# Transformer block: attention, retention and feed-forward with seven-product matrix multiplication

A Trainium2 kernel in Tile, and a series of changes to it. Each change is traced through the code, then its result is given.

The kernel normalizes 512 tokens and 16 meta tokens, runs attention and retention, merges them through gates, and ends with a gated feed-forward layer. Each float32 matmul operand is split into a high and a low float32r part, and the partial products, three in `feat_mm` and `tok_mm`, are accumulated in PSUM; most large products use a seven-product scheme of half-size blocks with precomputed sums. The last stage makes two passes over `NPF` = 11 blocks of `w_ffn_out`: the first loads every block and keeps the last five in SBUF, and the second reuses those five and reloads the other six. ScalarE and VectorE do the splits, VectorE and GpSimd the block sums, and the tile pools hand out slots by tag. Tile orders reads and writes of each tile, and `tc.keep_in_program_order` additionally holds chosen TensorE, VectorE and GpSimd instructions at their place in program order.

## The inputs

The reference program's inputs, by name, type and shape:

~~~text
x: float32 [1, 512, 1024]
meta_tokens: float32 [16, 1024]
w_in: float32 [1, 1024, 11264]
w_ret_out: float32 [1, 2048, 1024]
w_sb_out: float32 [1, 1024, 1024]
w_out: float32 [1, 1024, 1024]
w_ffn_in: float32 [1, 1024, 5632]
w_ffn_out: float32 [1, 2816, 1024]
norm_mix_pre: float32 [1, 1024]
norm_mix_post: float32 [1, 1024]
norm_ffn_pre: float32 [1, 1024]
norm_ffn_post: float32 [1, 1024]
~~~

## The kernel

This version passes the check below. Parts that the changes do not touch are left out, as marked.

~~~python
from contextlib import ExitStack
import numpy as np
import concourse.bass as bass
import concourse.tile as tile
from concourse import mybir
from concourse.masks import make_identity
from concourse._compat import with_exitstack
F32 = mybir.dt.float32
F32R = mybir.dt.float32r
AF = mybir.ActivationFunctionType
ALU = mybir.AluOpType
PSUM = bass.MemoryType.PSUM
P = 128
NM = 16
T = 512
L = NM + T
NT = T // P
D = 1024
KD = D // P
RH, DK, DV = 4, 256, 512
SH, DH = 16, 64
FF = 2816
NF = FF // P
O_RQ, O_RK, O_RV, O_RG = 0, 1024, 2048, 4096
O_SQ, O_SK, O_SV, O_GA, O_GB = 6144, 7168, 8192, 9216, 10240
LS = "left"
RS = "right"
# ... lines 28 to 46 left out
):
# ... lines 48 to 51 left out
    ps_p = ctx.enter_context(tc.tile_pool(name="ps_p", bufs=2, space=PSUM))
    ps_b = ctx.enter_context(tc.tile_pool(name="ps_b", bufs=2, space=PSUM))
    ps_ac = ctx.enter_context(ExitStack())
    ps_a = ps_ac.enter_context(tc.tile_pool(name="ps_a", bufs=2, space=PSUM))
    def bank_p():
        return ps_p.tile([P, 512], F32, tag="p", name="pp")
    def bank_a():
        return ps_a.tile([P, 2, 512], F32, tag="a", name="pa")
    def bank_b():
        return ps_b.tile([P, 512], F32, tag="b", name="pb")
    cst = ctx.enter_context(tc.tile_pool(name="cst", bufs=1, side=LS, reuse_waits="tile"))
    wraw = ctx.enter_context(tc.tile_pool(name="wraw", bufs=2, side=LS, reuse_waits="tile"))
    wun = ctx.enter_context(tc.tile_pool(name="wun", bufs=5, side=LS, reuse_waits="tile"))
    ident = cst.tile([P, P], F32, name="ident")
    make_identity(nc, ident)
    nhalf = cst.tile([P, 1], F32, name="nhalf")
    nc.vector.memset(nhalf, -0.5)
    pinned = [False]
    def keep(ins):
        return tc.keep_in_program_order(ins) if pinned[0] else ins
    def mm(*args, **kw):
        return keep(nc.tensor.matmul(*args, **kw))
    def turned(dst, src, idn):
        return keep(nc.tensor.transpose(dst, src, idn))
    def lo_of(lo, src, hi):
        nc.vector.tensor_tensor(lo, src, hi.bitcast(F32), op=ALU.subtract)
    def split(hi, lo, src):
        nc.scalar.activation(hi, src, AF.Copy)
        lo_of(lo, src, hi)
    def load_units(src, kn, cn, views, wun=wun):
        raw = wraw.tile([P, kn, cn], F32, tag="raw", name="raw")
        nc.sync.dma_start(raw, src.rearrange("(k p) c -> p k c", p=P))
        res = []
        for ks, kl, cs, cl in views:
            wh = wun.tile([P, kl, cl], F32R, tag="wh", name="wh")
            wl = wun.tile([P, kl, cl], F32R, tag="wl", name="wl")
            split(wh, wl, raw[:, ks : ks + kl, cs : cs + cl])
            res.append((wh, wl))
        return res
    def feat_units(src, kn=KD):
        cn = src.shape[1]
        return load_units(src, kn, cn, [(0, kn, c, P) for c in range(0, cn, P)])
    def feat_mm(dst, unit, xh, xl, kn=KD):
        wh, wl = unit
        for k in range(kn):
            mm(dst, wh[:, k, :], xh(k), start=(k == 0), stop=False)
            mm(dst, wh[:, k, :], xl(k), start=False, stop=False)
            mm(dst, wl[:, k, :], xh(k), start=False, stop=(k == kn - 1))
    def tok_mm(dst, units, xh, xl, first=True, last=True, k0=0):
        n = sum(u[0].shape[1] for u in units)
        i = 0
        for wh, wl in units:
            for kk in range(wh.shape[1]):
                k = k0 + i
                mm(dst, xh(k), wh[:, kk, :], start=(first and i == 0), stop=False)
                mm(dst, xh(k), wl[:, kk, :], start=False, stop=False)
                i += 1
                mm(dst, xl(k), wh[:, kk, :], start=False, stop=(last and i == n))
    def rstd_of(dst, ss, eps, scale, n=P):
        nc.vector.tensor_scalar(dst, ss, scale, eps, op0=ALU.mult, op1=ALU.add)
        nc.gpsimd.tensor_tensor(dst, dst, nhalf[:n], op=ALU.pow)
    H, KH = T // 2, KD // 2
    class Tokens:
        def __init__(self, xT, xL, off):
            self.xT, self.xL, self.off, self.sums = xT, xL, off, {}
        def quarter(self, i, j):
            k, t = slice(KH * i, KH * (i + 1)), slice(self.off + H * j, self.off + H * (j + 1))
            return self.xT[:, k, t], self.xL[:, k, t]
        def combine(self, pool, temps):
            f32 = lambda b: (b[0].bitcast(F32), b[1].bitcast(F32))
            b11, b12, b21, b22 = [f32(self.quarter(i, j)) for i in range(2) for j in range(2)]
            t1, t2, t3, t4, u1, u3 = temps
            def differ(eng, dst, p, q, tmp):
                eng.tensor_tensor(dst, p[0], q[0], op=ALU.subtract)
                eng.tensor_tensor(tmp, p[1], q[1], op=ALU.subtract)
                eng.tensor_tensor(dst, dst, tmp, op=ALU.add)
            def less(eng, dst, p, t):
                eng.tensor_tensor(dst, p[0], t, op=ALU.subtract)
                eng.tensor_tensor(dst, dst, p[1], op=ALU.add)
# ... lines 131 to 134 left out
            for n, t in ((2, t2), (3, t3), (1, t1), (4, t4)):
                th = pool.tile([P, KH, H], F32R, name=f"th{n}", bufs=1)
                tl = pool.tile([P, KH, H], F32R, name=f"tl{n}", bufs=1)
                split(th, tl, t)
                self.sums[n] = (th, tl)
        def operand(self, name):
            h, l = self.quarter(int(name[1]) - 1, int(name[2]) - 1) if name[0] == "b" else self.sums[int(name[1])]
            return (lambda k: h[:, k, :]), (lambda k: l[:, k, :])
    PRODUCTS = [("a11", "b11"), ("a12", "b21"), ("s2", "t2"), ("s3", "t3"), ("s1", "t1"), ("s4", "b22"), ("a22", "t4")]
    def wun_split(v):
        wh = wun.tile([P, v.shape[1], v.shape[2]], F32R, tag="wh", name="wh")
        wl = wun.tile([P, v.shape[1], v.shape[2]], F32R, tag="wl", name="wl")
        split(wh, wl, v)
        return wh, wl
    def feat_quarters(src, sums):
        raw = wraw.tile([P, KD, 2 * P], F32, tag="raw", name="raw")
# ... lines 151 to 153 left out
        x = sums.tile([P, KD, P], F32, tag="st", name="st")
        y = sums.tile([P, KD, P], F32, tag="st", name="st")
# ... lines 156 to 164 left out
    def tok_quarters(src, sums):
        raws = []
        for i in range(2):
            raw = wraw.tile([P, KH, 512], F32, tag="raw", name="raw")
# ... lines 169 to 172 left out
        x = sums.tile([P, KH, 256], F32, tag="st", name="st")
        y = sums.tile([P, KH, 256], F32, tag="st", name="st")
# ... lines 175 to 181 left out
        u["s2"], u["s3"], u["s1"] = wun_split(x), wun_split(y), wun_split(A21)
        u["s4"], u["a22"] = wun_split(A12), wun_split(A22)
        return u
    def seven(product, bank1, bank2, ub, after=None):
# ... lines 186 to 203 left out
    def feat_seven(u, tok, ub):
        def product(n, dst):
            a, b = PRODUCTS[n]
            feat_mm(dst, u[a], *tok.operand(b), KH)
        one = iter([bank_p, bank_p, lambda: bank_a()[:, 0, :]])
        seven(product, lambda: next(one)()[:, :H], lambda: bank_b().rearrange("p (a b) -> p a b", a=2), ub)
    def tok_seven(u, tok, ub):
        def product(n, dst):
            a, b = PRODUCTS[n]
            xh, xl = tok.operand(b)
            wh, wl = u[a]
            for s in range(2):
                ts_ = slice(s * P, (s + 1) * P)
                tok_mm(dst[:, s * 256 : (s + 1) * 256], [(wh, wl)], lambda k: xh(k)[:, ts_], lambda k: xl(k)[:, ts_])
        one = iter([bank_p, bank_p, bank_b])
        seven(product, lambda: next(one)(), bank_a, ub)
    hpool = ctx.enter_context(ExitStack())
    hn = hpool.enter_context(tc.tile_pool(name="hn", bufs=1, side=LS, reuse_waits="tile"))
    hT = hn.tile([P, KD, L], F32R, name="hT")
    hL = hn.tile([P, KD, L], F32R, name="hL")
    xm = hn.tile([P, KD, 48], F32R, name="xm")
    def xtok(k):
        return hT[:, k, NM:]
    def ltok(k):
        return hL[:, k, NM:]
    def meta_mm(dst, units):
        i = 0
        n = sum(u[0].shape[1] for u in units)
        for wh, wl in units:
            for kk in range(wh.shape[1]):
                mm(dst, xm[:, i, :], wh[:, kk, :], start=(i == 0), stop=False)
                i += 1
                mm(dst, xm[:, i - 1, :], wl[:, kk, :], start=False, stop=(i == n))
    mspc = ExitStack()
    msp = mspc.enter_context(tc.tile_pool(name="msp", bufs=1, side=RS, reuse_waits="tile"))
    mS = msp.tile([P, KD, T], F32, name="mS")
    NGE = 3
    gae = msp.tile([P, NGE, T], F32, name="gae")
    s2y = ExitStack()
    ypool = s2y.enter_context(tc.tile_pool(name="ypool", bufs=1, side=RS, reuse_waits="tile"))
    ysb = ypool.tile([P, KD, T], F32, name="ysb")
    class Work:
        def __init__(self):
            self.items, self.cur, self.units = [], None, {}
        def add(self, load, steps):
            self.items.append((load, steps))
        def step(self):
            while True:
                if self.cur is None:
# ... lines 253 to 257 left out
                    self.cur = steps(self.units.pop(id(load)))
                    if self.items and id(self.items[0][0]) not in self.units:
                        self.units[id(self.items[0][0])] = self.items[0][0]()
                try:
# ... lines 262 to 264 left out
        def drain(self):
            while self.step():
                pass
# ... lines 268 to 279 left out
    def feat_steps(dst, unit, xh, xl, kn=KD):
        wh, wl = unit
        for k in range(kn):
            mm(dst, wh[:, k, :], xh(k), start=(k == 0), stop=False)
            mm(dst, wh[:, k, :], xl(k), start=False, stop=False)
            mm(dst, wl[:, k, :], xh(k), start=False, stop=(k == kn - 1))
            yield 3 * xh(k).shape[-1]
# ... lines 287 to 296 left out
    with tc.tile_pool(name="s2", bufs=2, side=RS, reuse_waits="tile") as s2:
        mask = s2.tile([P, L], F32, name="mask", bufs=1)
        nc.gpsimd.memset(mask, 0.0)
        nc.gpsimd.affine_select(mask[:, T - P + NM :], mask[:, T - P + NM :], [[-1, P]], ALU.is_gt, 1.0, base=0, channel_multiplier=1)
        NS = 3
        sms = []
        ams = []
        vms = []
        for i in range(NS):
            t = s2.tile([P, L + 2], F32, name=f"sm{i}", bufs=1)
            nc.gpsimd.memset(t[:, L : L + 2], 1.0)
            sms.append(t)
        for i in range(2):
            am = s2.tile([48, T], F32R, name=f"am{i}", bufs=1)
            nc.gpsimd.memset(am.bitcast(F32), 0.0)
            ams.append(am)
            vm = s2.tile([48, 4, P], F32R, name=f"vm{i}", bufs=1)
            nc.gpsimd.memset(vm.bitcast(F32), 0.0)
            vms.append(vm)
        vts = {}
        class Values:
            def __init__(self, c):
                self.c = c
            def load(self):
                c = self.c
                src = w_in[:, O_SV + 256 * c : O_SV + 256 * (c + 1)]
                self.vt = vts[c] = s2.tile([P, NT, 4, P], F32R, tag="vt", name="vt")
                self.units = load_units(src, KD, 256, [(0, 4, 0, 256), (4, 4, 0, 256)])
            def part(self, js):
                vt = self.vt
                for j in js:
                    ps = bank_p()[:, :256]
                    t0 = NM + j * P
                    yield from tok_steps(ps, self.units, lambda k: hT[:, k, t0 : t0 + P], lambda k: hL[:, k, t0 : t0 + P])
                    pv = ps.rearrange("p (h d) -> p h d", h=4)
                    split(vt[:, j, :, 0:DH], vt[:, j, :, DH:], pv)
            def tail(self, bank=bank_p):
# ... lines 334 to 341 left out
                vs = s2.tile([NM, 256], F32, tag="vs", name="vs", bufs=1)
                nc.scalar.activation(vs, ps[32:48], AF.Copy)
                nc.vector.tensor_tensor(vs, ps[0:16], vs, op=ALU.add)
                vv = vs.rearrange("p (h d) -> p h d", h=4)
                vm = vms[self.c % 2]
                split(vm[0:16, :, 0:DH], vm[0:16, :, DH:], vv)
                nc.scalar.activation(vm[32:48, :, :], vm[0:16, :, :].bitcast(F32), AF.Copy)
            def first(self):
                return (self.load, lambda _: self.part((0, 1)))
            def second(self):
                def steps(_):
                    yield from self.part((2, 3))
                    yield from self.tail()
                return (lambda: None, steps)
        qks = {}
        flat = lambda t: t.rearrange("p a b -> p (a b)")
        def qk_work(work, p):
            def q_load():
                return feat_units(w_in[:, O_SQ + P * p : O_SQ + P * (p + 1)])
            def q_steps(us):
                ps = bank_p()
                yield from feat_steps(ps, us[0], xtok, ltok)
                qa = s2.tile([P, T], F32R, tag="qa", name="qa")
                qb = s2.tile([P, T], F32R, tag="qb", name="qb")
# ... lines 366 to 370 left out
            def k_load():
                return feat_units(w_in[:, O_SK + P * p : O_SK + P * (p + 1)])
            def k_steps(us):
                ka = s2.tile([P, 2, 264], F32R, tag="ka", name="ka")
                kb = s2.tile([P, 2, 264], F32R, tag="kb", name="kb")
                kl = s2.tile([P, 2, 264], F32R, tag="kl", name="kl")
# ... lines 377 to 389 left out
        def gate_work(work, off, f, dst):
            def load():
                return feat_units(w_in[:, off + P * f : off + P * (f + 1)])
            def steps(us):
                ps = bank_p()
                yield from feat_steps(ps, us[0], xtok, ltok)
                nc.scalar.activation(dst, ps, AF.Sigmoid)
            work.add(load, steps)
        cnt = [0]
        def score(p, hd, i):
            qs, kd, kl = qks[p]
            q, kk = qs[hd], kd[hd]
            hs = slice(0, 64) if hd == 0 else slice(64, 128)
            n = NM + (i + 1) * P
            r0 = L - n
            ts_ = slice(i * P, (i + 1) * P)
            z = bank_a()
            if n > 512:
# ... lines 408 to 412 left out
                o3 = lambda t: t.rearrange("p (a b) -> p a b", a=2)
            else:
                zv = z[:, 0, :n]
                mm(zv, q[:, ts_], kk[:, :n], start=True, stop=False)
# ... lines 417 to 421 left out
            sp = s2.tile([P, n], F32, tag=f"sp{i}", name="sp", bufs=2)
            nc.scalar.activation(o3(sp), zv, AF.Sigmoid, scale=0.125)
            rev = sm[:, r0:L][:, ::-1]
            nc.vector.tensor_tensor_scan(rev, rev, mask[:, r0:][:, ::-1], 1.0, op0=ALU.mult, op1=ALU.max)
            nc.gpsimd.affine_select(sp[:, n - P : n], sp[:, n - P : n], [[-1, P]], ALU.is_gt, 0.0, base=0, channel_multiplier=1)
            nc.vector.tensor_tensor(sp, sp, sm[:, r0 + 1 : L + 1], op=ALU.mult)
            return sp
        def turn_meta(hd, att):
            am = ams[hd]
            pt = bank_b()
            for i in range(NT):
                turned(pt[:NM, i * P : (i + 1) * P], att[i][:, 0:NM], ident)
            nc.scalar.activation(am[0:16, :], pt[:NM, :], AF.Copy)
            lo_of(am[32:48, :], pt[:NM, :], am[0:16, :])
        def turn(j, att):
            w = T - j * P
            pt = bank_b()
            for i in range(j, NT):
                turned(pt[:, (i - j) * P : (i - j + 1) * P], att[i][:, NM + j * P : NM + (j + 1) * P], ident)
            ah = s2.tile([P, w], F32R, tag=f"ah{j}", name="ah", bufs=1 + (j > 1))
            al = s2.tile([P, w], F32R, tag=f"al{j}", name="al", bufs=1 + (j > 1))
            split(ah, al, pt[:, :w])
            return ah, al
        def values(p, hd, aT):
# ... lines 446 to 449 left out
            for n, j in enumerate((3, 2, 1, 0)):
                for t in range(2):
                    mm(y[:, j * P :], vt[:, j, hl, :], aT[j][t], start=False, stop=(n == NT - 1 and t == 1))
            a, b = (slice(0, 64), slice(64, 128)) if hd == 0 else (slice(64, 128), slice(0, 64))
            nc.scalar.activation(ysb[a, p, :], y[b], AF.Copy)
            nc.vector.tensor_tensor(ysb[a, p, :], y[a], ysb[a, p, :], op=ALU.add)
        def pair(p):
            att = ({}, {})
            aT = ({}, {})
            def z(hd, i):
                att[hd][i] = score(p, hd, i)
            def t(hd, j):
                aT[hd][j] = turn(j, att[hd])
            def tm(hd, j):
                turn_meta(hd, att[hd])
            def pv(hd, j):
                values(p, hd, aT[hd])
            def nop(hd, j):
                pass
# ... lines 469 to 473 left out
            ]
            head = [(3.0, nop, 0, 0)] if p == 0 else []
            return [(w, lambda fn=fn, hd=hd, i=i: fn(hd, i)) for w, fn, hd, i in head + seq]
        NPAIR = SH // 2
        grow = s2.tile([KD, P], F32, name="grow", bufs=1)
        gcol = s2.tile([P, KD], F32, name="gcol", bufs=1)
# ... lines 480 to 482 left out
        def xload(i):
            if i == NT:
                nc.sync.dma_start(xts[i][:NM], meta)
            else:
                nc.sync.dma_start(xts[i], x[i * P : (i + 1) * P, :])
        def innorm(i):
            n = NM if i == NT else P
            c0 = 0 if i == NT else NM + i * P
            xt = xts[i]
            junk = mS[:, 2 * (i % 3) : 2 * (i % 3) + 2, :].rearrange("p a b -> p (a b)")
            ss = cst.tile([P, 1], F32, name=f"ss{i}")
            nc.scalar.activation(junk[:n], xt[:n], AF.Square, accum_out=ss[:n])
            rstd_of(ss[:n], ss[:n], 1e-6, 1.0 / D, n)
            for j in range(2):
                hx = s2.tile([P, 512], F32, tag=("qa", "qb")[j], name="hx")
                cs = slice(512 * j, 512 * (j + 1))
                nc.vector.scalar_tensor_tensor(hx[:n], xt[:n, cs], ss[:n], gps[:n, j, :], op0=ALU.mult, op1=ALU.mult)
                pt = bank_b().rearrange("p (a b) -> p a b", a=4)
                for a in range(4):
# ... lines 502 to 534 left out
        half = None
        pinned[0] = True
        for p in range(NPAIR):
            work = Work()
# ... lines 539 to 552 left out
            if p == NPAIR - 1:
                for f in range(NGE):
                    gate_work(work, O_GA, f, gae[:, f, :])
                    cols += KD * 3 * T if f + 1 < NGE else 0
            merge(pair(p), work, cols)
            work.drain()
    pinned[0] = False
    tpc = ExitStack()
    tpool = tpc.enter_context(tc.tile_pool(name="tpool", bufs=1, side=LS, reuse_waits="tile"))
    spill = ctx.enter_context(tc.tile_pool(name="spill", bufs=1, space=bass.MemoryType.DRAM))
    mS_d = spill.tile([P, KD, T], F32, name="mS_d")
    ga_d = spill.tile([P, NGE, T], F32, name="ga_d")
    nc.sync.dma_start(ga_d, gae)
    tokens = Tokens(hT, hL, NM)
    with tc.tile_pool(name="s3", bufs=1, side=RS, reuse_waits="tile") as s3:
        yh = s3.tile([P, KD, T], F32R, name="yh")
        yl = s3.tile([P, KD, T], F32R, name="yl")
        for k in range(KD):
            split(yh[:, k, :], yl[:, k, :], ysb[:, k, :])
        tokens.combine(tpool, [s3.tile([P, KH, H], F32, name=f"tt{i}") for i in range(6)])
        for f2 in range(4):
            us = feat_units(w_sb_out[:, 256 * f2 : 256 * (f2 + 1)])
            for e, u in enumerate(us):
                f = 2 * f2 + e
                ps = bank_p()
                feat_mm(ps, u, lambda k: yh[:, k, :], lambda k: yl[:, k, :])
                nc.vector.tensor_tensor(mS[:, f, :], ps, mS[:, f, :], op=ALU.mult)
                if e == 1:
                    nc.sync.dma_start(mS_d[:, f - 1 : f + 1, :], mS[:, f - 1 : f + 1, :])
# ... lines 582 to 584 left out
    RT = 3
    s4 = s4c.enter_context(tc.tile_pool(name="s4", bufs=2, side=RS, reuse_waits="tile"))
    cosT = s4.tile([P, L], F32, name="cosT", bufs=1)
    sinT = s4.tile([P, L], F32, name="sinT", bufs=1)
    nc.scalar.dma_start(cosT, rot[0])
    nc.scalar.dma_start(sinT, rot[1])
    xm2 = s4.tile([P, KH, 48], F32R, name="xm2", bufs=1)
    nc.vector.memset(xm2[:, :, 16:32].bitcast(F32), 0.0)
    xd = s4.tile([P, L], F32, tag="rt", name="xd", bufs=RT)[:, : 2 * KH * NM].rearrange("p (a b c) -> p a b c", a=2, b=KH)
    for i, t in enumerate((hT, hL)):
        nc.vector.tensor_tensor(xd[:, i], t[:, KH:KD, 0:NM].bitcast(F32), t[:, 0:KH, 0:NM].bitcast(F32), op=ALU.subtract)
    nc.vector.tensor_tensor(xd[:, 0], xd[:, 0], xd[:, 1], op=ALU.add)
    split(xm2[:, :, 0:16], xm2[:, :, 32:48], xd[:, 0])
    acc = s4.tile([P, KD, T], F32, name="acc", bufs=1)
    rvm = s4.tile([80, DV], F32R, name="rvm", bufs=1)
    nc.vector.memset(rvm.bitcast(F32), 0.0)
    smt = s4.tile([80, T], F32R, name="smt", bufs=1)
    nc.vector.memset(smt.bitcast(F32), 0.0)
    def tok_units(src, wun=wun):
        us = []
        kt = src.shape[0] // P
        for k in range(0, kt, 4):
            kn = min(4, kt - k)
            us += load_units(src[k * P : (k + kn) * P, :], kn, 512, [(q, 2, 0, 512) for q in range(0, kn, 2)], wun)
        return us
    def rv_proj(h):
        u = tok_quarters(w_in[:, O_RV + DV * h : O_RV + DV * (h + 1)], s4)
        ub = s4.tile([P, 4, 512], F32, tag="ub", name="ub", bufs=1)
        tok_seven(u, tokens, ub)
        ps = bank_b()[:48]
        for c, ws in ((0, ((xm[:, 0:KH], u["a11"]), (xm[:, KH:KD], u["a12"]))), (1, ((xm[:, 0:KH], u["s1"]), (xm2, u["a22"])))):
            cs = slice(256 * c, 256 * (c + 1))
            for i, (m, w) in enumerate(ws):
                for k in range(KH):
                    for j in range(2):
                        mm(ps[:, cs], m[:, k, :], w[j][:, k, :], start=(i + j + k == 0), stop=(i == 1 and j == 1 and k == KH - 1))
        vh = s4.tile([P, NT, DV], F32R, tag="vh", name="vh", bufs=1)
        vl = s4.tile([P, NT, DV], F32R, tag="vl", name="vl", bufs=1)
# ... lines 623 to 626 left out
        vs = s4.tile([P, L], F32, tag="rt", name="vs", bufs=RT)[:NM, :DV]
# ... lines 628 to 632 left out
    def rotate(x1, x2, c, s, shp, hl):
        def tmp():
            t = s4.tile([P, L], F32, tag="rt", name="rt", bufs=RT)
            return shp(t)
        t1, t2 = tmp(), tmp()
        nc.vector.tensor_tensor(t1, x1, c, op=ALU.mult)
        nc.vector.tensor_tensor(t2, x2, s, op=ALU.mult)
        nc.vector.tensor_tensor(t1, t1, t2, op=ALU.subtract)
        split(*hl[0], t1)
        t3, t4 = tmp(), tmp()
        nc.vector.tensor_tensor(t3, x1, s, op=ALU.mult)
        nc.vector.tensor_tensor(t4, x2, c, op=ALU.mult)
        nc.vector.tensor_tensor(t3, t3, t4, op=ALU.add)
        split(*hl[1], t3)
    def qk_tile():
        return s4.tile([P, L], F32R, tag="qk", name="qk", bufs=8)
    def ret_qk(h):
        uq = feat_quarters(w_in[:, O_RQ + DK * h : O_RQ + DK * (h + 1)], s4)
        pq = s4.tile([P, 4, H], F32, tag="ub", name="pq", bufs=1)
# ... lines 652 to 668 left out
    def ret_scores(h, q, k):
        st = []
        dec = s4.tile([P, L], F32, tag="dec", name="dec", bufs=1)
# ... lines 672 to 678 left out
        tm = s4.tile([P, T], F32, tag="rt", name="tm", bufs=RT)
        nc.vector.tensor_tensor(tm[:NM], pb[:NM], dec[0:NM, NM:], op=ALU.mult)
        split(smt[0:16, :], smt[32:48, :], tm[:NM])
        nc.scalar.activation(smt[64:80, :], smt[0:16, :].bitcast(F32), AF.Copy)
        for j in range(NT):
# ... lines 684 to 690 left out
            tm = s4.tile([P, T], F32, tag="rt", name="tm", bufs=RT)
            nc.vector.tensor_tensor(tm[:, :w], pb[:, :w], dec[:, :w], op=ALU.mult)
            sh = s4.tile([P, w], F32R, tag=f"sh{j}", name="sh", bufs=1)
            sl = s4.tile([P, w], F32R, tag=f"sl{j}", name="sl", bufs=1)
# ... lines 695 to 697 left out
    def ret_pv(h, st, vts, us, gts):
        for i in range(NT):
# ... lines 700 to 708 left out
            stt = s4.tile([P, 6], F32, tag="bn", name="bn")
            nc.vector.bn_stats(stt, y)
            mv = s4.tile([P, 2], F32, tag="mv", name="mv")
            nc.vector.bn_aggr(mv, stt)
            rs = s4.tile([P, 1], F32, tag="rs", name="rs")
            rstd_of(rs, mv[:, 1:2], 1e-5, 1.0)
            yn = s4.tile([P, DV], F32, tag="rt", name="yn", bufs=RT)
            nc.vector.tensor_scalar(yn, y, mv[:, 0:1], rs, op0=ALU.subtract, op1=ALU.mult)
            nc.vector.tensor_tensor(gts[i], yn, gts[i], op=ALU.mult)
    def ret_gate(u):
        ub = s4.tile([P, 4, 512], F32, tag="ub", name="ub", bufs=1)
        tok_seven(u, tokens, ub)
        g = s4.tile([P, NT, DV], F32, tag="g", name="g", bufs=1)
        for q in range(4):
            c, t = q // 2, q % 2
            dst = g[:, 2 * t : 2 * t + 2, 256 * c : 256 * (c + 1)]
            nc.scalar.activation(dst, ub[:, q, :].rearrange("p (a b) -> p a b", a=2), AF.Silu)
        return [g[:, i, :] for i in range(NT)]
# ... lines 727 to 746 left out
    def first(f, ps):
        nc.scalar.activation(acc[:, f, :], ps, AF.Copy)
    def add(f, ps):
        nc.vector.tensor_tensor(acc[:, f, :], ps, acc[:, f, :], op=ALU.add)
    vts = rv_proj(0)
    for h in range(RH):
# ... lines 753 to 758 left out
        if h + 1 < RH:
            vts = rv_proj(h + 1)
            ret_out(h, yT, first if h == 0 else add)
        else:
            gall = [s4.tile([P, 4, T], F32, tag=t, name="ga", bufs=1) for t in ("vh", "vl")]
            ga = [gall[f // 4][:, f % 4, :] for f in range(KD)]
            base = []
            for f in range(0, KD, 2):
                mb = s4.tile([P, 2, T], F32, tag="st", name="mb")
                nc.sync.dma_start(mb, mS_d[:, f : f + 2, :])
                base += [mb[:, 0, :], mb[:, 1, :]]
                def gate(f):
                    nc.vector.tensor_tensor(acc[:, f, :], acc[:, f, :], ga[f], op=ALU.mult)
                    nc.vector.tensor_tensor(acc[:, f, :], acc[:, f, :], base[f], op=ALU.add)
                for e in range(f, f + 2):
                    if e < NGE:
                        nc.sync.dma_start(ga[e], ga_d[:, e, :])
                    else:
                        (u,) = feat_units(w_in[:, O_GA + P * e : O_GA + P * (e + 1)])
                        ps = bank_p()
# ... lines 779 to 781 left out
            def merge(f, ps):
                t = s4.tile([P, L], F32, tag="rt", name="mg", bufs=RT)[:, :T]
                nc.vector.tensor_tensor(t, ps, ga[f], op=ALU.mult)
                nc.vector.tensor_tensor(t, t, acc[:, f, :], op=ALU.add)
                split(hT[:, f, NM:], hL[:, f, NM:], t)
# ... lines 787 to 789 left out
    s6 = ctx.enter_context(tc.tile_pool(name="s6", bufs=1, side=RS, reuse_waits="tile"))
    h2 = s6.tile([P, NT, D], F32, name="h2")
    s6c = ExitStack()
    sst = s6c.enter_context(tc.tile_pool(name="sst", bufs=2, side=RS, reuse_waits="tile"))
    n2 = s6c.enter_context(tc.tile_pool(name="n2", bufs=1, side=RS, reuse_waits="tile"))
    nT = n2.tile([P, KD, T], F32R, name="nT")
    nL = n2.tile([P, KD, T], F32R, name="nL")
    with tc.tile_pool(name="s6w", bufs=4, side=RS, reuse_waits="tile") as s6w, tc.tile_pool(
        name="s6t", bufs=2, side=RS, reuse_waits="tile"
    ) as s6t:
        gpost = s6t.tile([P, D], F32, name="gpost", bufs=1)
        gffn = s6t.tile([P, D], F32, name="gffn", bufs=1)
# ... lines 802 to 806 left out
        def col(name):
            return s6t.tile([P, 1], F32, tag=name, name=name, bufs=4)
        st = {}
        def out_half(i, c):
            t0 = NM + i * P
            if c == 0:
                st[i] = (s6t.tile([P, D], F32, tag="mix", name="mix", bufs=3), [col("sc0"), col("sc1")])
            mix, sc = st[i]
            cs = slice(512 * c, 512 * (c + 1))
            ps = bank_b() if i < 2 and c == 0 else bank_p()
            tok_mm(ps, us[c], lambda k: hT[:, k, t0 : t0 + P], lambda k: hL[:, k, t0 : t0 + P])
            sq = s6t.tile([P, 512], F32, tag="sq", name="sq")
            nc.scalar.activation(sq, ps, AF.Square, accum_out=sc[c])
            nc.vector.tensor_tensor(mix[:, cs], ps, gpost[:, cs], op=ALU.mult)
        def norms(i):
            mix, sc = st[i]
# ... lines 823 to 826 left out
            for c in range(2):
                cs = slice(512 * c, 512 * (c + 1))
                nc.vector.scalar_tensor_tensor(h2[:, i, cs], mix[:, cs], rs, h2[:, i, cs], op0=ALU.mult, op1=ALU.add)
                sq = s6t.tile([P, 512], F32, tag="sq", name="sq")
                nc.scalar.activation(sq, h2[:, i, cs], AF.Square, accum_out=sq2[c])
# ... lines 832 to 834 left out
            for c in range(2):
                cs = slice(512 * c, 512 * (c + 1))
                nc.vector.scalar_tensor_tensor(mix[:, cs], h2[:, i, cs], r2, gffn[:, cs], op0=ALU.mult, op1=ALU.mult)
        def turn2(i):
            mix, _ = st[i]
            for j in range(2):
                pt = bank_b().rearrange("p (a b) -> p a b", a=4)
                for a in range(4):
                    c = (4 * j + a) * P
                    turned(pt[:, a, :], mix[:, c : c + P], ident)
                ks = slice(4 * j, 4 * j + 4)
                split(nT[:, ks, i * P : (i + 1) * P], nL[:, ks, i * P : (i + 1) * P], pt)
        def ffn_units(f2):
            return [feat_units(w_ffn_in[:, o + 256 * f2 : o + 256 * (f2 + 1)]) for o in (0, FF)]
# ... lines 849 to 857 left out
        def begin(f, b, cs):
            feat_mm(early[f][:, b, cs], ffn0[b][f], lambda k: nT[:, k, cs], lambda k: nL[:, k, cs])
        begin(0, 0, slice(0, 3 * P)), begin(0, 1, slice(0, 3 * P))
        for f, b in begun:
            begin(f, b, slice(3 * P, T))
    hpool.close()
    gp = ctx.enter_context(tc.tile_pool(name="gp", bufs=1, side=LS, reuse_waits="tile"))
    NPF, NTA = NF // 2, 2
    gt = gp.tile([P, NPF, 4, H], F32, name="gt")
    tqa = gp.tile([P, NTA, 3, H], F32, name="tqa")
    tqs = {k: tqa[:, k] for k in range(NTA)}
    def gate_sums(k, eng=nc.gpsimd):
        b11, b12, b21, b22 = [gt[:, k, i, :] for i in range(4)]
        t2, t3, t4 = [tqs[k][:, i, :] for i in range(3)]
        sub = lambda d, p, q: keep2(eng.tensor_tensor(d, p, q, op=ALU.subtract))
        sub(t3, b22, b12)
        sub(b12, b12, b11)
        sub(t2, b22, b12)
        sub(t4, b21, t2)
    def keep2(ins):
        return tc.keep_in_program_order(ins)
    ntok = Tokens(nT, nL, 0)
    with tc.tile_pool(name="s7", bufs=2, side=RS, reuse_waits="tile") as s7:
        for f2 in range(NF // 2):
            if f2 == 0:
                ua, ub_ = ffn0
                for e in range(2):
                    f = 2 * f2 + e
                    ps = early[f] if f < 1 else bank_a()
                    for b, u in ((0, ua[e]), (1, ub_[e])):
                        if (f, b) not in begun:
                            feat_mm(ps[:, b, :], u, lambda k: nT[:, k, :], lambda k: nL[:, k, :])
                    s = s7.tile([P, T], F32, tag="ub", name="s")
                    nc.scalar.activation(s, ps[:, 0, :], AF.Silu)
                    nc.vector.tensor_tensor(gt[:, f2, 2 * e : 2 * e + 2, :], *[v.rearrange("p (t n) -> p t n", t=2) for v in (ps[:, 1, :], s)], op=ALU.mult)
                ntok.combine(s7, [gt[:, r] for r in range(NPF - 6, NPF)])
                continue
            ua, ub_ = [feat_quarters(w_ffn_in[:, o + 256 * f2 : o + 256 * (f2 + 1)], sst) for o in (0, FF)]
            qa, qb = [s7.tile([P, 4, H], F32, tag="ub", name="ub") for _ in range(2)]
            feat_seven(ua, ntok, qa)
            nc.scalar.activation(qa, qa, AF.Silu)
            feat_seven(ub_, ntok, qb)
            nc.vector.tensor_tensor(gt[:, f2], qb, qa, op=ALU.mult)
            if f2 - 1 < NTA:
                gate_sums(f2 - 1)
    s6c.close()
    g0p = ctx.enter_context(tc.tile_pool(name="g0p", bufs=2, side=RS, reuse_waits="tile"))
    g0 = [g0p.tile([P, 4, H], F32R, tag="x", name=n) for n in ("gh0", "gl0")]
    ps_ac.close()
    ps_c = ctx.enter_context(tc.tile_pool(name="ps_c", bufs=4, space=PSUM))
    def bank_c():
        return ps_c.tile([P, 512], F32, tag="c", name="pc")
    KEPT = NPF - 5
    SLOTS = ("wgwsswgwssw", "gwsswg")
    with tc.tile_pool(name="s8", bufs=2, side=RS, reuse_waits="tile") as s8:
        gfin = s8.tile([P, D], F32, name="gfin", bufs=1)
        nc.scalar.dma_start(gfin, g_ffn_post.to_broadcast([P, D]))
        fo = s8.tile([P, NT, D], F32, name="fo", bufs=1)
        tqb = s8.tile([P, NPF - NTA, 3, H], F32, name="tqb", bufs=1)
        for k in range(NTA, NPF):
            tqs[k] = tqb[:, k - NTA]
        def col(name):
            return s8.tile([P, 1], F32, tag=name, name=name, bufs=NT)
        part = [[] for _ in range(NT)]
        def square(i, cs):
            sc = col(f"s{len(part[i])}")
            part[i].append(sc)
            sq = s8.tile([P, 512], F32, tag="sq", name="sq")
            nc.scalar.activation(sq[:, : cs.stop - cs.start], fo[:, i, cs], AF.Square, accum_out=sc)
        def gained(i, cs, eng=nc.gpsimd):
            keep2(eng.tensor_tensor(fo[:, i, cs], fo[:, i, cs], gfin[:, cs], op=ALU.mult))
        def rms(i):
            ss, rs = part[i][0], col("rs")
            for o in part[i][1:]:
                nc.vector.tensor_tensor(ss, ss, o, op=ALU.add)
            nc.vector.tensor_scalar(rs, ss, 1.0 / D, 1e-6, op0=ALU.mult, op1=ALU.add)
            keep2(nc.gpsimd.tensor_tensor(rs, rs, nhalf, op=ALU.pow))
            return rs
        def fin(i, rs):
            for c in range(2):
                cs = slice(512 * c, 512 * (c + 1))
                nc.vector.scalar_tensor_tensor(fo[:, i, cs], fo[:, i, cs], rs, h2[:, i, cs], op0=ALU.mult, op1=ALU.add)
                nc.sync.dma_start(out[i * P : (i + 1) * P, cs], fo[:, i, cs])
        raws, gs, ws = {}, {}, {}
        def gate_split(k, b):
            if b == 1 and k == orders[1][-1]:
                g0[:] = [g0p.tile([P, 4, H], F32R, tag="x", name=n) for n in ("gh1", "gl1")]
            parts = (((gt[:, k, 0:2], (0, 4)), (tqs[k][:, 0:2], (2, 3))), ((gt[:, k, 2:4], (1, 5)), (tqs[k][:, 2:3], (6,))))
            for i, (src, ms) in enumerate(parts[b]):
                n = len(ms)
                pool = (s8, gp)[(b * NPF + orders[b].index(k)) % 2]
                if k == orders[0][0] and b == 0 or k == orders[1][-1] and b == 1:
                    gh, gl = [g[:, 2 * i : 2 * i + 2] for g in g0]
                else:
                    gh = pool.tile([P, 2, H], F32R, tag="gh", name="gh", bufs=2)
                    gl = pool.tile([P, 2, H], F32R, tag="gl", name="gl", bufs=2)
                split(gh[:, :n], gl[:, :n], src)
                for j, m in enumerate(ms):
                    gs[k, m] = gh[:, j, :], gl[:, j, :]
        def weights(k, b):
            kept = k >= KEPT
            if b == 0 or not kept:
                slot = SLOTS[b][k]
                if slot == "w":
                    raw = wraw.tile([P, 4, 512], F32, tag="raw", name="raw")
                elif slot == "g":
                    raw = gp.tile([P, 4, 512], F32, tag="rawg", name="rawg")
                else:
                    raw = s8.tile([P, 4, 512], F32, tag="raws", name="raws", bufs=2)
                src = w_ffn_out[2 * k * P : 2 * (k + 1) * P, :].rearrange("(k p) c -> p k c", p=P)
                nc.sync.dma_start(raw.rearrange("p (k a) c -> p k (a c)", k=2), src)
                raws[k] = raw
            raw = raws[k]
            a11, a21, a12, a22 = [raw[:, i, :] for i in range(4)]
            at = lambda u, i: (u[0][:, i, :], u[1][:, i, :])
            tt = lambda d, p, q, op: keep2(nc.gpsimd.tensor_tensor(d, p, q, op=op))
            vv = lambda d, p, q, op: nc.vector.tensor_tensor(d, p, q, op=op)
            if b == 0:
                x = g0p.tile([P, 2, 512], F32, tag="x", name="x") if kept else raw[:, 2:4, :]
                s1, s2 = x[:, 0, :], x[:, 1, :]
                tt(s1, a21, a22, ALU.add)
                vv(a21, a11, a21, ALU.subtract)
                (tt if k < NTA else vv)(s2, a22, a21, ALU.subtract)
                u, v = wun_split(raw[:, 0:2, :]), wun_split(x)
                ws.setdefault(k, {}).update({0: at(u, 0), 3: at(u, 1), 4: at(v, 0), 2: at(v, 1)})
            else:
                u = wun_split(raw[:, 2:4, :])
                if not kept:
                    vv(a21, a11, a21, ALU.subtract)
                tt(a21, a22, a21, ALU.subtract)
                tt(a11, a12, a21, ALU.subtract)
                v = wun_split(raw[:, 0:1, :])
                ws[k].update({1: at(u, 0), 6: at(u, 1), 5: at(v, 0)})
        def product(n, k, start, stop, ss=(0, 1)):
            (xh, xl), (wh, wl) = gs[k, n], ws[k][n]
            for s in ss:
                ts_ = slice(s * P, (s + 1) * P)
                for dst, cs in ps[n][s]:
                    mm(dst, xh[:, ts_], wh[:, cs], start=start, stop=False)
                    mm(dst, xh[:, ts_], wl[:, cs], start=False, stop=False)
                    mm(dst, xl[:, ts_], wh[:, cs], start=False, stop=stop)
        full = slice(0, 512)
        AHEAD = 2
        orders = [list(range(NPF)), list(range(KEPT, NPF)) + list(range(KEPT))[::-1]]
        for b in range(2):
            order = orders[b]
            prods = ((0, 2, 3, 4), (1, 6, 5))[b]
            ps = {n: [[(f(), full)] for _ in range(2)] for n, f in zip(prods, (bank_p, bank_b, bank_c, bank_c))}
# ... lines 1006 to 1008 left out
            TAIL = 1 if b == 0 else 2
            for n, k in enumerate(order):
                if b == 0 or n >= AHEAD:
                    weights(k, b)
                    gate_split(k, b)
                if b == 0 and NTA <= k + 2 < NPF:
                    gate_sums(k + 2)
                if b == 1 and n >= NPF - 3:
                    product(1, k, False, n == NPF - 1)
                    product(6, k, False, n == NPF - 1)
                elif n < NPF - TAIL:
                    for m in prods:
                        product(m, k, n == 0, False)
            rest = order[NPF - TAIL :]
            pinned[0] = b == 1
            def finish(n, ss=(0, 1)):
                for k in rest:
                    product(n, k, False, k == rest[-1], ss)
            one = lambda n, s: ps[n][s][0][0]
            q = lambda c, t, s: fo[:, 2 * t + s, 512 * c : 512 * (c + 1)]
            plus = lambda d, p, o: nc.vector.tensor_tensor(d, p, o, op=ALU.add)
            c0, c1 = slice(0, 512), slice(512, 1024)
            if b == 0:
                finish(0)
                for k in orders[1][:AHEAD]:
                    weights(k, 1)
                gate_split(orders[1][0], 1)
                for s in range(2):
                    nc.scalar.activation(q(0, 0, s), one(0, s), AF.Copy)
                for n, dst, src in ((2, (0, 1), (0, 0)), (3, (1, 0), (0, 1)), (4, (1, 1), (1, 0)), (4, (0, 1), (0, 1))):
                    if dst != src:
                        finish(n)
                    if dst == (1, 1):
                        gate_split(orders[1][1], 1)
                    for s in range(2):
                        plus(q(*dst, s), one(n, s), q(*src, s))
                        if dst == (1, 1):
                            square(2 + s, c1)
                            gained(2 + s, c1)
            else:
                product(5, order[-3], False, False)
                for n, c, cs in ((1, 0, c0), (6, 1, c1)):
# ... lines 1051 to 1063 left out
                for s in range(2):
                    for d, cs in ps[5][s]:
                        plus(fo[:, 2 + s, cs], d, fo[:, 2 + s, cs])
                        square(2 + s, cs)
                        gained(2 + s, cs, nc.vector)
                for s in range(2):
                    fin(2 + s, rms(2 + s))
_INS = [
# ... lines 1072 to 1074 left out
_OUTS = [((1, T, D), "float32")]
def _tables():
    half = DK // 2
    inv = 10000.0 ** (-np.arange(half, dtype=np.float64) / half)
    inv = inv.astype(np.float32)
    ang = (inv[:, None] * np.arange(L, dtype=np.float32)[None, :]).astype(np.float32).astype(np.float64)
    rot = np.stack([np.cos(ang), np.sin(ang)]).astype(np.float32)
    lg = np.log1p(-(2.0 ** (-5.0 - np.arange(RH, dtype=np.float64))))
    diff = np.arange(L)[None, :] - np.arange(P)[:, None]
    dec = np.where(diff >= 0, np.exp(lg[:, None, None] * np.maximum(diff, 0)[None]), 0.0) * DK**-0.5
    return rot, dec.astype(np.float32)
def kernel(**inputs):
# ... lines 1087 to 1094 left out
    for name, a in given:
        arrays[f"in_{name}_dram"] = a
        args.append(nc.dram_tensor(f"in_{name}_dram", a.shape, _mybir.dt.from_np(a.dtype), kind="ExternalInput").ap())
    for i, (shape, dtype) in enumerate(_OUTS):
        dt = _mybir.dt.from_np(np.dtype(dtype))
        args.append(nc.dram_tensor(f"out_{i}_dram", shape, dt, kind="ExternalOutput").ap())
# ... lines 1101 to 1105 left out
~~~

## The check

Each version is built for the chip and then run in the instruction-level simulator with its race detector on. The run must end, and the outputs must be finite and agree with the reference within bounds. A version can fail by a data race (a PSUM bank conflict among them), a semaphore race, a deadlock, NaN or inf, wrong values, a read of memory that it has not written, or a refusal by the build. The simulator fills memory that was never written with NaN and refuses most reads of bytes that still belong to an earlier tile. Tile gives a tile its slot at its first write; tiles of one tag take their slots in the order in which the code first writes them, while other ready work may be reordered; a deadlock over slots is found when the kernel is built.

## Change 1, to the kernel above

~~~diff
--- before.py
+++ after.py
@@ -862,7 +862,7 @@
             begin(f, b, slice(3 * P, T))
     hpool.close()
     gp = ctx.enter_context(tc.tile_pool(name="gp", bufs=1, side=LS, reuse_waits="tile"))
-    NPF, NTA = NF // 2, 2
+    NPF, NTA = NF // 2, 3
     gt = gp.tile([P, NPF, 4, H], F32, name="gt")
     tqa = gp.tile([P, NTA, 3, H], F32, name="tqa")
     tqs = {k: tqa[:, k] for k in range(NTA)}
@@ -908,6 +908,7 @@
     def bank_c():
         return ps_c.tile([P, 512], F32, tag="c", name="pc")
     KEPT = NPF - 5
+    POOLS = (0,1,2)
     SLOTS = ("wgwsswgwssw", "gwsswg")
     with tc.tile_pool(name="s8", bufs=2, side=RS, reuse_waits="tile") as s8:
         gfin = s8.tile([P, D], F32, name="gfin", bufs=1)
@@ -925,7 +926,9 @@
             sq = s8.tile([P, 512], F32, tag="sq", name="sq")
             nc.scalar.activation(sq[:, : cs.stop - cs.start], fo[:, i, cs], AF.Square, accum_out=sc)
         def gained(i, cs, eng=nc.gpsimd):
-            keep2(eng.tensor_tensor(fo[:, i, cs], fo[:, i, cs], gfin[:, cs], op=ALU.mult))
+            ins = eng.tensor_tensor(fo[:, i, cs], fo[:, i, cs], gfin[:, cs], op=ALU.mult)
+            if pinned[0]:
+                keep2(ins)
         def rms(i):
             ss, rs = part[i][0], col("rs")
             for o in part[i][1:]:
@@ -954,6 +957,10 @@
                 split(gh[:, :n], gl[:, :n], src)
                 for j, m in enumerate(ms):
                     gs[k, m] = gh[:, j, :], gl[:, j, :]
+        def last_sums(k):
+            a11, s3, a12, a22 = [raws[k][:, i, :] for i in range(4)]
+            keep2(nc.gpsimd.tensor_tensor(s3, a22, s3, op=ALU.subtract))
+            keep2(nc.gpsimd.tensor_tensor(a11, a12, s3, op=ALU.subtract))
         def weights(k, b):
             kept = k >= KEPT
             if b == 0 or not kept:
@@ -1013,6 +1020,8 @@
                     gate_split(k, b)
                 if b == 0 and NTA <= k + 2 < NPF:
                     gate_sums(k + 2)
+                if b == 0 and k > KEPT:
+                    last_sums(k - 1)
                 if b == 1 and n >= NPF - 3:
                     product(1, k, False, n == NPF - 1)
                     product(6, k, False, n == NPF - 1)
@@ -1030,6 +1039,7 @@
             c0, c1 = slice(0, 512), slice(512, 1024)
             if b == 0:
                 finish(0)
+                last_sums(NPF - 1)
                 for k in orders[1][:AHEAD]:
                     weights(k, 1)
                 gate_split(orders[1][0], 1)
~~~

The change sets `NTA` to 3, adds an unread `POOLS`, applies `keep2` in `gained` only while `pinned[0]` is set, and adds `last_sums` with calls in the first pass. Two things are to be checked: whether each kept `raws[k]` has its `a21` and `a11` rows updated exactly once before `wun_split(raw[:, 0:1, :])`, and whether `gate_sums` fills every `tqs[k]` once before `gate_split` reads it.

`last_sums(k)` replaces row 1 of `raws[k]` by `a22` minus row 1, then row 0 by `a12` minus the new row 1. `KEPT` is 6, so `if b == 0 and k > KEPT` calls it for blocks 6 to 9, and the call after `finish(0)` adds block 10. In `weights(k, 1)` the lines `tt(a21, a22, a21, ALU.subtract)` and `tt(a11, a12, a21, ALU.subtract)` still stand outside `if not kept:` and run for all eleven blocks. Blocks 0 to 5 are updated once. In blocks 6 to 10 row 1 starts as s3 = a11 - a21, becomes s2 = a22 - s3, then a22 - s2 = s3 again. Row 0 ends as a12 - s3, where a12 - s2 is needed.

With `NTA` 3, `f2 - 1 < NTA` runs `gate_sums` for 0, 1 and 2, and `NTA <= k + 2 < NPF` runs 3 to 10, two steps before their `gate_split`. That place holds.

`wun_split(raw[:, 0:1, :])` feeds product 5 a wrong matrix in five blocks. `ps[5]` is added to `fo[:, 2 + s, cs]`, so tokens 256 to 511 come out wrong.

Verdict: it gives wrong values.

Result: the version gave wrong values.

~~~text
output 0 (1, 512, 1024): relative error 4.374e-01 (under 2e-2 is asked for); farthest at (0, 349, 21): -5.122466087341309 for 20.582656860351562
~~~

## Change 2, to the kernel above

~~~diff
--- before.py
+++ after.py
@@ -862,7 +862,7 @@
             begin(f, b, slice(3 * P, T))
     hpool.close()
     gp = ctx.enter_context(tc.tile_pool(name="gp", bufs=1, side=LS, reuse_waits="tile"))
-    NPF, NTA = NF // 2, 2
+    NPF, NTA = NF // 2, 3
     gt = gp.tile([P, NPF, 4, H], F32, name="gt")
     tqa = gp.tile([P, NTA, 3, H], F32, name="tqa")
     tqs = {k: tqa[:, k] for k in range(NTA)}
~~~

The change raises `NTA` from 2 to 3, which moves one set of gate sums from `tqb` to `tqa` and one more `s2` subtraction in `weights` to GpSimd. Two things are to be checked: whether `gp` with the larger `tqa` fits beside the pools open during `s7`, and whether `gate_sums(2)` runs exactly once, before `gate_split(2, 0)` reads `tqs[2]`.

With `NTA` 3, `tqa` takes 9,216 bytes per partition and `gp` 70,656. During `s7` the left side also holds `wraw` (16,384) and `wun` (40,960); the right side holds `h2` (16,384), `sst` (8,192), `nT` and `nL` (32,768) and `s7` (40,960). The sum is 226,304 bytes beside `cst`. The unchanged kernel reaches 226,816 during `s8`: 124,928 on the left, and `h2`, `g0p` and `s8` (77,312) on the right. The Trainium skill's SBUF page gives 224 KiB active, 229,376 bytes, and about 208 KiB where the DMA-descriptor scratch is taken out; the unchanged kernel passes above that second figure, so its own peak is the measure here. In `s8` the sum stays, because `tqb` shrinks by the 3,072 bytes that `tqa` gains. The pools fit.

`f2 - 1 < NTA` now calls `gate_sums(2)` at `f2` 3, after `gt[:, 2]` was written at `f2` 2. `NTA <= k + 2 < NPF` covers only 3 to 10, so the in-place update of `b12` happens once, a whole loop before `gate_split(2, 0)`.

Block 2's `s2` follows its own `s1` on GpSimd. It waits only for the Vector write of `a21`, which needs that `s1` and the load. No wait points forward.

Verdict: it passes the check.

Result: the version passed the check.

## Change 3, to the kernel above

This one passes the check and is taken as given; a later change starts from it.

~~~diff
--- before.py
+++ after.py
@@ -954,6 +954,10 @@
                 split(gh[:, :n], gl[:, :n], src)
                 for j, m in enumerate(ms):
                     gs[k, m] = gh[:, j, :], gl[:, j, :]
+        def last_sums(k):
+            a11, s3, a12, a22 = [raws[k][:, i, :] for i in range(4)]
+            keep2(nc.gpsimd.tensor_tensor(s3, a22, s3, op=ALU.subtract))
+            keep2(nc.gpsimd.tensor_tensor(a11, a12, s3, op=ALU.subtract))
         def weights(k, b):
             kept = k >= KEPT
             if b == 0 or not kept:
~~~

## Change 4, on top of change 3

~~~diff
--- before.py
+++ after.py
@@ -862,7 +862,7 @@
             begin(f, b, slice(3 * P, T))
     hpool.close()
     gp = ctx.enter_context(tc.tile_pool(name="gp", bufs=1, side=LS, reuse_waits="tile"))
-    NPF, NTA = NF // 2, 2
+    NPF, NTA = NF // 2, 3
     gt = gp.tile([P, NPF, 4, H], F32, name="gt")
     tqa = gp.tile([P, NTA, 3, H], F32, name="tqa")
     tqs = {k: tqa[:, k] for k in range(NTA)}
@@ -908,6 +908,7 @@
     def bank_c():
         return ps_c.tile([P, 512], F32, tag="c", name="pc")
     KEPT = NPF - 5
+    POOLS = (0,1,2)
     SLOTS = ("wgwsswgwssw", "gwsswg")
     with tc.tile_pool(name="s8", bufs=2, side=RS, reuse_waits="tile") as s8:
         gfin = s8.tile([P, D], F32, name="gfin", bufs=1)
@@ -925,7 +926,9 @@
             sq = s8.tile([P, 512], F32, tag="sq", name="sq")
             nc.scalar.activation(sq[:, : cs.stop - cs.start], fo[:, i, cs], AF.Square, accum_out=sc)
         def gained(i, cs, eng=nc.gpsimd):
-            keep2(eng.tensor_tensor(fo[:, i, cs], fo[:, i, cs], gfin[:, cs], op=ALU.mult))
+            ins = eng.tensor_tensor(fo[:, i, cs], fo[:, i, cs], gfin[:, cs], op=ALU.mult)
+            if pinned[0]:
+                keep2(ins)
         def rms(i):
             ss, rs = part[i][0], col("rs")
             for o in part[i][1:]:
@@ -981,15 +984,14 @@
                 s1, s2 = x[:, 0, :], x[:, 1, :]
                 tt(s1, a21, a22, ALU.add)
                 vv(a21, a11, a21, ALU.subtract)
-                (tt if k < NTA else vv)(s2, a22, a21, ALU.subtract)
+                (tt if k in POOLS else vv)(s2, a22, a21, ALU.subtract)
                 u, v = wun_split(raw[:, 0:2, :]), wun_split(x)
                 ws.setdefault(k, {}).update({0: at(u, 0), 3: at(u, 1), 4: at(v, 0), 2: at(v, 1)})
             else:
                 u = wun_split(raw[:, 2:4, :])
                 if not kept:
                     vv(a21, a11, a21, ALU.subtract)
-                tt(a21, a22, a21, ALU.subtract)
-                tt(a11, a12, a21, ALU.subtract)
+                    last_sums(k)
                 v = wun_split(raw[:, 0:1, :])
                 ws[k].update({1: at(u, 0), 6: at(u, 1), 5: at(v, 0)})
         def product(n, k, start, stop, ss=(0, 1)):
@@ -1034,6 +1036,7 @@
             c0, c1 = slice(0, 512), slice(512, 1024)
             if b == 0:
                 finish(0)
+                last_sums(NPF - 1)
                 for k in orders[1][:AHEAD]:
                     weights(k, 1)
                 gate_split(orders[1][0], 1)
~~~

The change moves the second pass's two GpSimd subtractions into `last_sums`, called in `weights` for reloaded blocks and after `finish(0)` for block `NPF - 1`, alters `NTA` and `gained`, and adds `POOLS`. Two things are to be checked: whether every kept block from `KEPT` to `NPF - 1` gets `last_sums` once before `wun_split(raw[:, 0:1, :])`, and whether `last_sums` overwrites `a21` and `a11` only after their first-pass reads.

In `weights(k, 1)` the call `last_sums(k)` stands inside `if not kept:`, so it runs for blocks 0 to 5. The only other call is `last_sums(NPF - 1)`, which is block 10. `KEPT` is 6, and the first-pass loop holds no call. Blocks 6, 7, 8 and 9 are never updated: row 0 is still the loaded `a11`, and row 1 still holds a11 - a21 from the first pass. For these four blocks `wun_split(raw[:, 0:1, :])` splits `a11`, where product 5 needs a12 - (a22 - (a11 - a21)).

For block 10, the first-pass readers of rows 0 and 1 are the `s1` sum, the Vector subtraction into `a21`, the `s2` subtraction and `wun_split(raw[:, 0:2, :])`, all traced before `finish(0)`. Products read the split tiles, not `raw`, and Tile holds the GpSimd writes behind the recorded reads. Blocks 0 to 5 use freshly loaded tiles. This place holds.

Product 5 thus accumulates four wrong terms of eleven in `ps[5]`. `plus(fo[:, 2 + s, cs], d, fo[:, 2 + s, cs])` carries them into tokens 256 to 511, which come out finite and wrong.

Verdict: it gives wrong values.

Result: the version gave wrong values.

~~~text
output 0 (1, 512, 1024): relative error 2.893e-01 (under 2e-2 is asked for); farthest at (0, 292, 375): 12.718168258666992 for -4.516346454620361
~~~

## Change 5, on top of change 2

This one passes the check and is taken as given; a later change starts from it.

~~~diff
--- before.py
+++ after.py
@@ -908,6 +908,7 @@
     def bank_c():
         return ps_c.tile([P, 512], F32, tag="c", name="pc")
     KEPT = NPF - 5
+    POOLS = (0,1,2)
     SLOTS = ("wgwsswgwssw", "gwsswg")
     with tc.tile_pool(name="s8", bufs=2, side=RS, reuse_waits="tile") as s8:
         gfin = s8.tile([P, D], F32, name="gfin", bufs=1)
@@ -977,7 +978,7 @@
                 s1, s2 = x[:, 0, :], x[:, 1, :]
                 tt(s1, a21, a22, ALU.add)
                 vv(a21, a11, a21, ALU.subtract)
-                (tt if k < NTA else vv)(s2, a22, a21, ALU.subtract)
+                (tt if k in POOLS else vv)(s2, a22, a21, ALU.subtract)
                 u, v = wun_split(raw[:, 0:2, :]), wun_split(x)
                 ws.setdefault(k, {}).update({0: at(u, 0), 3: at(u, 1), 4: at(v, 0), 2: at(v, 1)})
             else:
~~~

## Change 6, to the kernel above

~~~diff
--- before.py
+++ after.py
@@ -946,7 +946,7 @@
             for i, (src, ms) in enumerate(parts[b]):
                 n = len(ms)
                 pool = (s8, gp)[(b * NPF + orders[b].index(k)) % 2]
-                if k == orders[0][0] and b == 0 or k == orders[1][-1] and b == 1:
+                if k == 0 and b == 0:
                     gh, gl = [g[:, 2 * i : 2 * i + 2] for g in g0]
                 else:
                     gh = pool.tile([P, 2, H], F32R, tag="gh", name="gh", bufs=2)
~~~

The change makes `gate_split` use `g0` only for block 0 of the first pass, so the second pass's last block takes `gh` and `gl` from a pool. Two things are to be checked: whether the `gp` slots for that block can be freed by `product(5, order[-3])` without a cycle of waits, and whether the new `gh1` and `gl1` tiles may stay unwritten in `g0p`.

The second pass ends with block 0 at position 10, and `order[-3]` is block 2 at position 8. The pool index is (11 + 10) % 2 = 1 and (11 + 8) % 2 = 1, so both use `gp`, where `gh` has two slots. Each block takes two `gh` tiles: one for products 1 and 5, one for product 6. From position 8 the loop runs products 1 and 6 only. Block 2's product-6 tile is released there, and block 0's first `gh` takes its slot.

Block 2's other `gh` stays held for `product(5, order[-3], False, False)`. That call comes after the loop with `pinned[0]` true, so `mm` keeps its matmuls in program order behind the loop's matmuls. The circle closes: block 0's second `gh` waits for product 5 of block 2, that product stands behind `product(6, k, ...)` of block 0, and this one reads the second `gh`. No slot can be freed.

The new `gh1` and `gl1` are never written or read, so they take no slot. The build stops on the `gp` slots.

Verdict: it deadlocks.

Result: the version deadlocked.

~~~text
DeadlockException: Deadlock detected!
Tile gh_12283 (needed by I-12285, InstActivation from kernel.py::79) is waiting for a slot of tag 'gh' (without tag= or offset=, a tile's tag is its name) of pool 'gp' (bufs=2); all of that tag's slots are held by gh_12211, gh_12279.
If the tiles on a line above must be live at the same time, raise bufs= for their tag or give some of them another tag.
  line 1101, in kernel: with _tile.TileContext(nc, schedule_with_timeline_sim=True) as tc:
~~~

## Change 7, on top of change 5

~~~diff
--- before.py
+++ after.py
@@ -908,7 +908,7 @@
     def bank_c():
         return ps_c.tile([P, 512], F32, tag="c", name="pc")
     KEPT = NPF - 5
-    POOLS = (0,1,2)
+    POOLS = (0,1,2,4,6,8,10)
     SLOTS = ("wgwsswgwssw", "gwsswg")
     with tc.tile_pool(name="s8", bufs=2, side=RS, reuse_waits="tile") as s8:
         gfin = s8.tile([P, D], F32, name="gfin", bufs=1)
@@ -926,7 +926,9 @@
             sq = s8.tile([P, 512], F32, tag="sq", name="sq")
             nc.scalar.activation(sq[:, : cs.stop - cs.start], fo[:, i, cs], AF.Square, accum_out=sc)
         def gained(i, cs, eng=nc.gpsimd):
-            keep2(eng.tensor_tensor(fo[:, i, cs], fo[:, i, cs], gfin[:, cs], op=ALU.mult))
+            ins = eng.tensor_tensor(fo[:, i, cs], fo[:, i, cs], gfin[:, cs], op=ALU.mult)
+            if pinned[0]:
+                keep2(ins)
         def rms(i):
             ss, rs = part[i][0], col("rs")
             for o in part[i][1:]:
~~~

The change extends `POOLS` to send the `s2` subtraction of blocks 4, 6, 8 and 10 to GpSimd, and applies `keep2` in `gained` only while `pinned[0]` is set. Two things are to be checked: whether the `keep2` order on GpSimd can be met together with the waits for `raw` and `x` slots, and whether `gained` overwrites `fo` only after `square` has read it.

The kept GpSimd work at step k is the `s1` sum, the `s2` subtraction if k is in `POOLS`, and, at steps 1 to 8, the four subtractions of `gate_sums(k + 2)`. `s1` waits for the load and, from block 6, for one of two `x` slots. `s2` needs no further slot: its target is row 3 of `raw`, or the second half of the `x` tile that `s1` already wrote. It waits for the Vector write of `a21`, which needs only `s1` and the load. The slots themselves are freed by splits and products of earlier blocks: the five `wun` slots make block k wait for products of blocks k - 3 and k - 2, whose gate sums stand earlier in the GpSimd order. Every wait points backward, so the order can be met.

`pinned[0]` is false in the first pass, so its two `gained` calls are no longer kept. Each `square(2 + s, c1)` is traced directly before `gained(2 + s, c1)` on the same slice. Tile records the ScalarE read and holds the GpSimd write behind it, with or without `keep2`. `fin` reads `fo` later and waits for that write.

Verdict: it passes the check.

Result: the version passed the check.

## Change 8, on top of change 2

~~~diff
--- before.py
+++ after.py
@@ -908,6 +908,7 @@
     def bank_c():
         return ps_c.tile([P, 512], F32, tag="c", name="pc")
     KEPT = NPF - 5
+    POOLS = (0,1,2)
     SLOTS = ("wgwsswgwssw", "gwsswg")
     with tc.tile_pool(name="s8", bufs=2, side=RS, reuse_waits="tile") as s8:
         gfin = s8.tile([P, D], F32, name="gfin", bufs=1)
@@ -925,7 +926,9 @@
             sq = s8.tile([P, 512], F32, tag="sq", name="sq")
             nc.scalar.activation(sq[:, : cs.stop - cs.start], fo[:, i, cs], AF.Square, accum_out=sc)
         def gained(i, cs, eng=nc.gpsimd):
-            keep2(eng.tensor_tensor(fo[:, i, cs], fo[:, i, cs], gfin[:, cs], op=ALU.mult))
+            ins = eng.tensor_tensor(fo[:, i, cs], fo[:, i, cs], gfin[:, cs], op=ALU.mult)
+            if pinned[0]:
+                keep2(ins)
         def rms(i):
             ss, rs = part[i][0], col("rs")
             for o in part[i][1:]:
~~~

The change adds a tuple `POOLS` that nothing reads and makes `gained` call `keep2` only while `pinned[0]` is set. Two things are to be checked: whether the first pass's `gained` multiplies each `fo` slice after `square` reads it and before `fin` does, and whether the remaining `keep2` order on GpSimd can be met without a cycle of waits.

In the first pass `pinned[0] = b == 1` gives false, so the `gained` calls for `fo[:, 2, c1]` and `fo[:, 3, c1]` lose `keep2`. For each slice the code traces `plus`, which writes it on VectorE, then `square`, which reads it on ScalarE, then `gained`, which multiplies it in place on GpSimd. `fin` comes at the end of the second pass and reads `fo[:, i, cs]`. Tile follows accesses of `fo`: the multiply waits for the square's read, and `fin` waits for the multiply. These edges come from the bytes touched, not from `keep2`. The order of the three accesses holds.

The kept GpSimd chain still contains the sums in `weights`, `gate_sums`, the power in `rms`, and any second-pass `gained` call on GpSimd, for which `pinned[0]` is true. The change takes two members out of that chain and adds none. The two multiplies take no slot either: `fo` has one buffer, first written by the `AF.Copy` and `plus` lines. Fewer order constraints over the same slots and data leave no new wait, so no circle can arise.

Verdict: it passes the check.

Result: the version passed the check.

## Change 9, on top of change 8

~~~diff
--- before.py
+++ after.py
@@ -908,7 +908,7 @@
     def bank_c():
         return ps_c.tile([P, 512], F32, tag="c", name="pc")
     KEPT = NPF - 5
-    POOLS = (0,1,2)
+    POOLS = range(11)
     SLOTS = ("wgwsswgwssw", "gwsswg")
     with tc.tile_pool(name="s8", bufs=2, side=RS, reuse_waits="tile") as s8:
         gfin = s8.tile([P, D], F32, name="gfin", bufs=1)
@@ -980,7 +980,7 @@
                 s1, s2 = x[:, 0, :], x[:, 1, :]
                 tt(s1, a21, a22, ALU.add)
                 vv(a21, a11, a21, ALU.subtract)
-                (tt if k < NTA else vv)(s2, a22, a21, ALU.subtract)
+                (tt if k in POOLS else vv)(s2, a22, a21, ALU.subtract)
                 u, v = wun_split(raw[:, 0:2, :]), wun_split(x)
                 ws.setdefault(k, {}).update({0: at(u, 0), 3: at(u, 1), 4: at(v, 0), 2: at(v, 1)})
             else:
~~~

The change sets `POOLS` to `range(11)` and selects the engine of the `s2` subtraction by membership in it, which places that subtraction on GpSimd for every block. Two things are to be checked: whether the longer `keep2` order on GpSimd can be met together with the slot waits of `x` and `raw`, and whether each `s2` subtraction follows the Vector write of `a21`.

In the version it starts from, `k < NTA` with `NTA` 3 put blocks 0 to 2 on GpSimd; `range(11)` moves blocks 3 to 10 there too. In the kept order each `s2` stands directly after its own `s1`. For blocks 3 to 5 it writes row 3 of a `raw` tile already loaded for `s1`; for blocks 6 to 10 it writes the second half of the `x` tile whose slot `s1` took. It asks for no slot of its own. A later `x`, such as block 8's, waits for `wun_split(x)` of block 6. That split needs block 6's sums, earlier in the GpSimd order, and `wun` slots freed by products of blocks 3 and 4, whose gate sums ran at steps 1 and 2. No kept instruction waits for a later one.

`vv(a21, a11, a21, ALU.subtract)` is traced before `s2`, and `s2` reads that row. Tile sees a VectorE write followed by a GpSimd read of the same bytes and makes GpSimd wait. The write itself waits for the read of `a21` by `s1`. Each `s2` therefore gets a22 - (a11 - a21).

Verdict: it passes the check.

Result: the version passed the check.

## Change 10, on top of change 8

~~~diff
--- before.py
+++ after.py
@@ -862,7 +862,7 @@
             begin(f, b, slice(3 * P, T))
     hpool.close()
     gp = ctx.enter_context(tc.tile_pool(name="gp", bufs=1, side=LS, reuse_waits="tile"))
-    NPF, NTA = NF // 2, 3
+    NPF, NTA = NF // 2, 2
     gt = gp.tile([P, NPF, 4, H], F32, name="gt")
     tqa = gp.tile([P, NTA, 3, H], F32, name="tqa")
     tqs = {k: tqa[:, k] for k in range(NTA)}
@@ -908,7 +908,7 @@
     def bank_c():
         return ps_c.tile([P, 512], F32, tag="c", name="pc")
     KEPT = NPF - 5
-    POOLS = (0,1,2)
+    POOLS = (0,1,2,8,9,10)
     SLOTS = ("wgwsswgwssw", "gwsswg")
     with tc.tile_pool(name="s8", bufs=2, side=RS, reuse_waits="tile") as s8:
         gfin = s8.tile([P, D], F32, name="gfin", bufs=1)
@@ -980,7 +980,7 @@
                 s1, s2 = x[:, 0, :], x[:, 1, :]
                 tt(s1, a21, a22, ALU.add)
                 vv(a21, a11, a21, ALU.subtract)
-                (tt if k < NTA else vv)(s2, a22, a21, ALU.subtract)
+                (tt if k in POOLS else vv)(s2, a22, a21, ALU.subtract)
                 u, v = wun_split(raw[:, 0:2, :]), wun_split(x)
                 ws.setdefault(k, {}).update({0: at(u, 0), 3: at(u, 1), 4: at(v, 0), 2: at(v, 1)})
             else:
~~~

The change returns `NTA` to 2, extends `POOLS` with 8, 9 and 10, and selects the engine of the `s2` subtraction by `k in POOLS`. Two things are to be checked: whether the `keep2` order on GpSimd can be met together with the kept blocks' waits for `x` slots in `g0p`, and whether `gate_sums(2)` fills `tqs[2]` in `tqb` before `gate_split(2, 0)` reads it.

Blocks 0 to 2 were on GpSimd already; `POOLS` adds 8, 9 and 10. Two `x` slots exist, held first by `gh0` and `gl0` until block 0's products at step 0. Blocks 6 and 7 take them, and blocks 8, 9 and 10 wait for the splits of 6, 7 and 8. `s1` makes that wait; `s2` writes the second half of the same tile right after it in the kept order, waiting only for the Vector write of `a21`. Block 6's split needs `wun` slots freed by products of blocks 3 and 4, whose gate sums GpSimd ran at steps 1 and 2. For block 10 the same chain leads to `s2` of block 8 and to gate sums of steps 3 and 4. All of it is earlier work, so the order can be met.

With `NTA` 2, `f2 - 1 < NTA` covers `gate_sums` 0 and 1, and `NTA <= k + 2 < NPF` covers 2 to 10. `gate_sums(2)` runs once, at step 0, into `tqb[:, 0]`, which is `tqs[2]`. `gate_split(2, 0)` is traced at step 2, and Tile makes its reads wait for those writes.

Verdict: it passes the check.

Result: the version passed the check.
